# A change to a kernel

A Trainium2 kernel in Tile. Each change is traced through the code before it is run; then its result is given, and at the end why.

## The inputs

From the reference program:

~~~python
D_MODEL = 1024
BATCH = 1
SEQ = 512
DEPTH = 2
DEC_BATCH = 8
DEC_SEQ = 1
PAST_LEN = 1024
PAGE_SIZE = 128
N_A_LAYERS = DEPTH // 2
N_B_LAYERS = DEPTH - N_A_LAYERS
HG_HEADS = 8
HG_DK = D_MODEL // HG_HEADS
HG_DV = D_MODEL // HG_HEADS
HG_CHUNK = 64
N_Q_HEADS = 16
N_KV_HEADS = 4
GROUP = N_Q_HEADS // N_KV_HEADS
HEAD_DIM = D_MODEL // N_Q_HEADS
WINDOW = 128
D_FF = 4 * D_MODEL
ROPE_THETA = 10000.0
EPS = 1e-6
ATTN_SCALE = 1.0 / math.sqrt(HEAD_DIM)
kernel_name = "yoco_hgrn2_swa_sink_decoder_step"
F32 = jnp.float32
_drawn_inputs = setup_inputs
def setup_inputs(seed: int = 0) -> dict:
    key = jax.random.key(seed)
    ks = jax.random.split(key, 32)
    n = lambda k, shape, s: jax.random.normal(k, shape, dtype=F32) * s
    D = D_MODEL
    return {
        "x_prompt": n(ks[0], (BATCH, SEQ, D), 1.0),
        "x_sample": n(ks[1], (DEC_BATCH, DEC_SEQ, D), 1.0),
        "c_prompt": n(ks[2], (BATCH, D), 1.0),
        "c_sample": n(ks[3], (DEC_BATCH, D), 1.0),
        "state_hgrn": n(ks[4], (N_A_LAYERS, DEC_BATCH, HG_HEADS, HG_DK, HG_DV), 0.3),
        "cache_k": n(ks[5], (DEC_BATCH, WINDOW, N_KV_HEADS, HEAD_DIM), 1.0),
        "cache_v": n(ks[6], (DEC_BATCH, WINDOW, N_KV_HEADS, HEAD_DIM), 1.0),
        "w_ada": n(ks[7], (DEPTH, D, 6 * D), 0.5 * D ** -0.5),
        "b_ada": n(ks[8], (DEPTH, 6 * D), 0.02),
        "norm1_g": 1.0 + n(ks[9], (DEPTH, D), 0.02),
        "norm2_g": 1.0 + n(ks[10], (DEPTH, D), 0.02),
        "hg_w_in": n(ks[11], (N_A_LAYERS, D, 4 * D), D ** -0.5),
        "hg_w_out": n(ks[12], (N_A_LAYERS, D, D), D ** -0.5),
        "hg_lower_bounds": n(ks[13], (N_A_LAYERS, D), 0.1),
        "hg_gn_g": 1.0 + n(ks[14], (N_A_LAYERS, HG_DV), 0.02),
        "kv_w_ada": n(ks[15], (D, 2 * D), 0.5 * D ** -0.5),
        "kv_b_ada": n(ks[16], (2 * D,), 0.02),
        "kv_norm_g": 1.0 + n(ks[17], (D,), 0.02),
        "w_kv": n(ks[18], (D, 2 * N_KV_HEADS * HEAD_DIM), D ** -0.5),
        "k_norm_g": 1.0 + n(ks[19], (HEAD_DIM,), 0.02),
        "w_q": n(ks[20], (N_B_LAYERS, D, N_Q_HEADS * HEAD_DIM), D ** -0.5),
        "q_norm_g": 1.0 + n(ks[21], (N_B_LAYERS, HEAD_DIM), 0.02),
        "sinks": n(ks[22], (N_B_LAYERS, N_Q_HEADS), 0.5),
        "w_o": n(ks[23], (N_B_LAYERS, N_Q_HEADS * HEAD_DIM, D), (N_Q_HEADS * HEAD_DIM) ** -0.5),
        "w_up": n(ks[24], (DEPTH, D, D_FF), D ** -0.5),
        "w_down": n(ks[25], (DEPTH, D_FF, D), D_FF ** -0.5),
    }
def setup_inputs(seed=0):
    import zlib
    import numpy as np
    out = dict(_drawn_inputs(seed))
    spreads = {}
    factors = {'norm1_g': 2.794,
     'norm2_g': 4.55,
     'hg_gn_g': 8.0,
     'kv_norm_g': 8.929,
     'k_norm_g': 7.855,
     'q_norm_g': 64.0,
     'sinks': 64.0,
     'kv_b_ada': 2.837}
    for name, (base, spread) in spreads.items():
        noise = np.random.default_rng([zlib.crc32(name.encode()), seed]).standard_normal(out[name].shape)
        drawn = base * np.exp(spread * noise) if base else spread * noise
        out[name] = __import__('jax').numpy.asarray(drawn.astype(out[name].dtype))
    for name, factor in factors.items():
        out[name] = (out[name] * factor).astype(out[name].dtype)
    return out
~~~

## The kernel

This version passes the check below.

~~~python
from contextlib import ExitStack
import concourse.bass as bass
import concourse.tile as tile
from concourse import mybir
from concourse.masks import make_identity
from concourse._compat import with_exitstack
F32 = mybir.dt.float32
F32R = mybir.dt.float32r
U32 = mybir.dt.uint32
AF = mybir.ActivationFunctionType
ALU = mybir.AluOpType
AX = mybir.AxisListType
P = 128
D = 1024
KT = D // P
L = 512
NS = 8
T = L + NS
HEADS = 8
NB = L // P
FF = 4096
NQ, NKV, HD = 16, 4, 64
GROUP = NQ // NKV
EPS = 1e-6
SCALE = 0.125
LEVELS = (1, 2, 4, 8, 16)
WB = 4
PRIO = 400
HALVES = ((0, 256), (256, 520))
SH1, SC1, G1, SH2, SC2, G2 = range(6)
KVSH, KVSC = 12, 13
def _ap(base, offset, dims):
    return bass.AP(base.tensor, base.offset + offset, [list(base.ap[0])] + [list(d) for d in dims])
@with_exitstack
def yoco_kernel(ctx: ExitStack, tc: tile.TileContext, I, O, dbg=None):
    nc = tc.nc
    pe, dve, act, pool, sp = nc.tensor, nc.vector, nc.scalar, nc.gpsimd, nc.sync
    def open_pool(stack, name, bufs=1, psum=False):
        if psum:
            return stack.enter_context(tc.tile_pool(name=name, bufs=bufs, space=bass.MemoryType.PSUM))
        return stack.enter_context(tc.tile_pool(name=name, bufs=bufs))
    cst = open_pool(ctx, "cst")
    wp = open_pool(ctx, "wp", 2)
    actp = open_pool(ctx, "actp")
    tmp = open_pool(ctx, "tmp", 4)
    adas = {}
    mmp = open_pool(ctx, "mmp", 4, psum=True)
    psp = open_pool(ctx, "psp", 4, psum=True)
    def ps():
        return psp.tile([P, 512], F32, name="ps")
    def mmt():
        return mmp.tile([P, 512], F32, name="mm")
    def dump(name, ap):
        if dbg is not None and name in dbg:
            sp.dma_start(out=dbg[name], in_=ap)
    ident = cst.tile([P, P], F32, name="ident")
    make_identity(nc, ident)
    ones = cst.tile([P, P], F32, name="ones")
    pool.memset(ones, 1.0)
    X = cst.tile([P, KT, T], F32, name="X")
    MOD = cst.tile([P, 14, KT, 9], F32, name="MOD")
    cT = cst.tile([P, KT, 32], F32, name="cT")
    BT = cst.tile([P, 112], F32, name="BT")
    GT = cst.tile([P, 49], F32, name="GT")
    lbt = cst.tile([P, 2, KT], F32, name="lbt")
    acc = cst.tile([P, 5 * P], F32, name="acc")
    pool.memset(acc[:, T:], 0.0)
    pool.memset(cT, 0.0)
    expo = cst.tile([P, 8], F32, name="expo")
    pool.memset(expo, -0.5)
    N1 = [GT[:, 8 * l:8 * l + 8] for l in range(2)]
    N2 = [GT[:, 16 + 8 * l:24 + 8 * l] for l in range(2)]
    KVN = GT[:, 32:40]
    GN = GT[:, 48:49]
    def bc(ap, axis, n):
        a = ap.unsqueeze(axis)
        s = list(a.shape)
        s[axis] = n
        return a.broadcast_to(s)
    def ada(vec, half):
        if vec < 12:
            src = I["w_ada"][vec // 6, :, (vec % 6) * D + half * 512:(vec % 6) * D + half * 512 + 512]
        else:
            src = I["kv_w_ada"][:, (vec - 12) * D + half * 512:(vec - 12) * D + half * 512 + 512]
        src = src.rearrange("(r k p) f -> r p k f", p=P, k=4)
        acc_ps = ps()
        for r in range(2):
            wt = adas["p"].tile([P, 4, 512], F32, name="adaw")
            sp.dma_start(out=wt, in_=src[r])
            for kk in range(4):
                pe.matmul(acc_ps[32 * kk:32 * kk + 32, :], cT[:, 4 * r + kk, :], wt[:, kk, :],
                          start=(r == 0), stop=(r == 1))
        sb = tmp.tile([P, 512], F32, name="adasb", bufs=1)
        act.copy(sb, acc_ps)
        tp = ps()
        for t in range(4):
            pe.transpose(out=tp[:, t * P:(t + 1) * P], in_=sb[:, t * P:(t + 1) * P], identity=ident)
        red = tmp.tile([P, 4, 9], F32, name="adared", bufs=1)
        dve.tensor_reduce(red, tp.rearrange("p (t g j) -> p t j g", t=4, g=4)[:, :, 0:9, :], axis=AX.X, op=ALU.add)
        ks = slice(half * 4, half * 4 + 4)
        b = BT[:, vec * 8 + half * 4:vec * 8 + half * 4 + 4]
        dst = MOD[:, vec, ks, :]
        dve.tensor_tensor(dst, red, bc(b, 2, 9), ALU.add)
        g = {SC1: N1[0], SC2: N2[0], 6 + SC1: N1[1], 6 + SC2: N2[1], KVSC: KVN}.get(vec)
        if g is not None:
            dve.scalar_tensor_tensor(dst, dst, 1.0, bc(g[:, ks], 2, 9), ALU.add, ALU.mult)
    def square_acc(j, h):
        a, b = HALVES[h]
        if j == 0:
            act.activation(acc[:, a:b], X[:, 0, a:b], AF.Square)
        else:
            sq = tmp.tile([P, 264], F32, name="sq", tag="t")
            act.activation(sq[:, 0:b - a], X[:, j, a:b], AF.Square)
            dve.tensor_tensor(acc[:, a:b], acc[:, a:b], sq[:, 0:b - a], ALU.add)
    def rstd_bcast(h):
        a, b = HALVES[h]
        t0, nt = ((0, 2), (2, 3))[h]
        pm = ps()
        for t in range(nt):
            pe.matmul(pm[:, t:t + 1], acc[:, (t0 + t) * P:(t0 + t + 1) * P], ones[:, 0:1], start=True, stop=True)
        rs = tmp.tile([P, 2, 3], F32, name="rs", bufs=2)
        dve.tensor_scalar(rs[:, 0, 0:nt], pm[:, 0:nt], 1.0 / D, EPS, ALU.mult, ALU.add)
        pool.tensor_tensor(rs[:, 1, 0:nt], rs[:, 0, 0:nt], expo[:, 0:nt], ALU.pow)
        dg = tmp.tile([P, 3, P], F32, name="dg", bufs=1)
        dve.tensor_tensor(dg[:, 0:nt], bc(ident, 1, nt), bc(rs[:, 1, 0:nt], 2, P), ALU.mult)
        rb = ps()
        pe.matmul(rb[:, 0:b - a], ones, dg.rearrange("p a b -> p (a b)")[:, 0:b - a], start=True, stop=True)
        return rb[:, 0:b - a]
    def split_into(dst_hi, dst_lo, src, lo_eng=None):
        act.copy(dst_hi, src)
        (lo_eng or dve).tensor_tensor(dst_lo, src, dst_hi.bitcast(F32), ALU.subtract)
    def modulate(A, rb, h, va, vb):
        a = HALVES[h][0]
        for j in range(KT):
            t = tmp.tile([P, 264], F32, name="h0", tag="t")[:, 0:256]
            dve.scalar_tensor_tensor(t, X[:, j, a:a + 256], MOD[:, va, j, 8:9], rb[:, 0:256], ALU.mult, ALU.mult)
            hi = A[:, 0, j, a:a + 256]
            act.activation(hi, t, AF.Identity, bias=MOD[:, vb, j, 8:9])
            dve.scalar_tensor_tensor(A[:, 1, j, a:a + 256], t, MOD[:, vb, j, 8:9], hi.bitcast(F32),
                                     ALU.add, ALU.subtract)
            if h and j == 0:
                hs = tmp.tile([P, KT, NS], F32, name="hs", bufs=1)
                dve.tensor_tensor(hs, X[:, :, L:T], MOD[:, va, :, 0:NS], ALU.mult)
                dve.tensor_tensor(hs, hs, bc(rb[:, 256:264], 1, KT), ALU.mult)
                dve.tensor_tensor(hs, hs, MOD[:, vb, :, 0:NS], ALU.add)
                split_into(A[:, 0, :, L:T], A[:, 1, :, L:T], hs)
    def new_A():
        return actp.tile([P, 2, KT, T], F32R, name="A")
    def load_w(src):
        nk, cols = src.shape[0] // P, src.shape[1]
        raw = wp.tile([P, 2048], F32, name="wraw")[:, 0:nk * cols].rearrange("p (k f) -> p k f", k=nk)
        sp.dma_start(out=raw, in_=src.rearrange("(k p) f -> p k f", p=P))
        return raw
    def split_w(raw, lo_eng=None):
        nk, cols = raw.shape[1], raw.shape[2]
        w = wp.tile([P, 2, 1024], F32R, name="wsp", bufs=WB)[:, :, 0:nk * cols]
        w = w.rearrange("p s (k f) -> p s k f", k=nk)
        split_into(w[:, 0], w[:, 1], raw, lo_eng)
        return w
    def mm_half(w, A, h, k0=0):
        a, b = HALVES[h]
        nk = w.shape[2]
        m = mmt()
        for k in range(nk):
            for wi, ai in ((0, 0), (0, 1), (1, 0)):
                pe.matmul(m[:, 0:b - a], w[:, wi, k, :], A[:, ai, k0 + k, a:b],
                          start=(k == 0 and wi == 0 and ai == 0), stop=(k == nk - 1 and wi == 1))
        return m[:, 0:b - a]
    def residual(m, j, h, vg):
        a = HALVES[h][0]
        xv = X[:, j, a:a + 256]
        dve.scalar_tensor_tensor(xv, m[:, 0:256], MOD[:, vg, j, 8:9], xv, ALU.mult, ALU.add)
        if h:
            t = tmp.tile([P, NS], F32, name="xst")
            dve.tensor_tensor(t, m[:, 256:264], MOD[:, vg, j, 0:NS], ALU.mult)
            dve.tensor_tensor(X[:, j, L:T], X[:, j, L:T], t, ALU.add)
    def project(wsrc, A, vg, k0=0, nk=KT, by_half=False, lo_eng=None, after=None):
        for hs in (((0,), (1,)) if by_half else ((0, 1),)):
            for s in range(4):
                raw = load_w(wsrc[k0 * P:(k0 + nk) * P, s * 256:(s + 1) * 256])
                for f in range(2):
                    w = split_w(raw[:, :, f * P:(f + 1) * P], lo_eng)
                    for h in hs:
                        residual(mm_half(w, A, h, k0), 2 * s + f, h, vg)
                        if after:
                            after(2 * s + f, h)
    def mlp(l, A, up, fill, after):
        U = {}
        def up_chunk(c):
            u = up.tile([P, 2, KT, T], F32R, name="u")
            for s in range(4):
                raw = load_w(I["w_up"][l, :, c * D + s * 256:c * D + (s + 1) * 256])
                for f in range(2):
                    w = split_w(raw[:, :, f * P:(f + 1) * P])
                    j = 2 * s + f
                    for h in range(2):
                        a, b = HALVES[h]
                        m = mm_half(w, A, h)
                        r = tmp.tile([P, 264], F32, name="rl", tag="t")[:, 0:b - a]
                        act.activation(r, m, AF.Relu)
                        dve.tensor_tensor(r, r, r, ALU.mult)
                        split_into(u[:, 0, j, a:b], u[:, 1, j, a:b], r)
                if fill:
                    ada(*fill.pop(0))
            U[c] = u
        def down_chunk(c):
            project(I["w_down"][l, c * D:(c + 1) * D, :], U.pop(c), 6 * l + G2, by_half=(c == 3 and l == 0),
                    after=after if c == 3 else None)
        up_chunk(0)
        for c in range(1, 4):
            up_chunk(c)
            down_chunk(c - 1)
        down_chunk(3)
    stA = ctx.enter_context(ExitStack())
    adas["p"] = open_pool(stA, "adaA", 1)
    with ExitStack() as st:
        sup = open_pool(st, "sup")
        keep = adas["p"]
        adas["p"] = open_pool(st, "adaS", 5)
        C = sup.tile([72, P], F32, name="C")
        sp.dma_start(out=C[0:64, :], in_=I["c_sample"].rearrange("j (k p) -> (j k) p", p=P))
        sp.dma_start(out=C[64:72, :], in_=I["c_prompt"].rearrange("j (k p) -> (j k) p", p=P))
        sig = sup.tile([72, P], F32, name="sig")
        act.activation(sig, C, AF.Sigmoid)
        dve.tensor_tensor(sig, sig, C, ALU.mult)
        p0 = ps()
        pe.transpose(out=p0[:, 0:72], in_=sig, identity=ident[0:72, 0:72])
        dve.tensor_copy(cT[:, :, 0:9], p0[:, 0:72].rearrange("p (j k) -> p k j", k=KT))
        BR = sup.tile([112, P], F32, name="BR")
        sp.dma_start(out=BR[0:96, :], in_=I["b_ada"].rearrange("l (r p) -> (l r) p", p=P))
        sp.dma_start(out=BR[96:112, :], in_=I["kv_b_ada"].rearrange("(r p) -> r p", p=P))
        GR = sup.tile([49, P], F32, name="GR")
        for r0, n in ((0, "norm1_g"), (16, "norm2_g"), (40, "hg_lower_bounds"), (48, "hg_gn_g")):
            src = I[n].rearrange("l (r p) -> (l r) p", p=P)
            sp.dma_start(out=GR[r0:r0 + src.shape[0], :], in_=src)
        sp.dma_start(out=GR[32:40, :], in_=I["kv_norm_g"].rearrange("(r p) -> r p", p=P))
        p1 = ps()
        pe.transpose(out=p1[:, 0:112], in_=BR, identity=ident[0:112, 0:112])
        pe.transpose(out=p1[:, 112:161], in_=GR, identity=ident[0:49, 0:49])
        dve.tensor_copy(BT, p1[:, 0:112])
        dve.tensor_copy(GT, p1[:, 112:161])
        for v in (SH1, SC1):
            ada(v, 0)
        xs = sup.tile([NS, D], F32, name="xs")
        sp.dma_start(out=xs, in_=I["x_sample"].rearrange("b t d -> (b t) d"))
        xt = sup.tile([P, NB, D], F32, name="xt")
        for n in range(NB):
            sp.dma_start(out=xt[:, n, :], in_=I["x_prompt"][0, n * P:(n + 1) * P, :])
        p2 = ps()
        for j in range(KT):
            pe.transpose(out=p2[:, j * NS:(j + 1) * NS], in_=xs[:, j * P:(j + 1) * P], identity=ident[0:NS, 0:NS])
        dve.tensor_copy(X[:, :, L:T], p2[:, 0:64].rearrange("p (j s) -> p j s", s=NS))
        for j in range(KT):
            pj = ps()
            for n in range(NB):
                pe.transpose(out=pj[:, n * P:(n + 1) * P], in_=xt[:, n, j * P:(j + 1) * P], identity=ident)
            dve.tensor_copy(X[:, j, 0:L], pj)
            for h in range(2):
                square_acc(j, h)
        for v in (SH1, SC1):
            ada(v, 1)
        lraw = GT[:, 40:48]
        lm = sup.tile([P, 4, KT], F32, name="lm")
        dve.tensor_copy(lm[:, 0], lraw)
        dve.tensor_tensor(lm[:, 1], lraw, lm[:, 0], ALU.subtract)
        act.activation(lm[:, 1], lm[:, 1], AF.Exp)
        dve.reciprocal(lm[:, 2], lm[:, 1])
        dve.tensor_tensor(lm[:, 3], lm[:, 1], lm[:, 2], ALU.mult)
        dve.tensor_tensor(lbt[:, 0], lm[:, 3], lm[:, 3], ALU.subtract)
        dve.tensor_scalar(lbt[:, 1], lbt[:, 0], -1.0, 1.0, ALU.mult, ALU.add)
        adas["p"] = keep
    A = new_A()
    for h in range(2):
        modulate(A, rstd_bcast(h), h, SC1, SH1)
    dump("X0", X)
    with ExitStack() as st:
        hg = open_pool(st, "hg")
        hg2 = open_pool(st, "hg2", 2)
        o32 = hg.tile([P, HEADS, T], F32, name="o32")
        masks = hg.tile([P, len(LEVELS), P], F32, name="masks")
        sp.dma_start(out=masks, in_=I["hg_masks"].rearrange("l s t -> s l t"))
        masks_u = masks.bitcast(U32)
        dlt = hg.tile([P, 10], F32, name="dlt")
        sp.dma_start(out=dlt, in_=I["hg_delta"])
        smps = [hg.tile([P, 3, 4, 32], F32, name=f"smp{i}") for i in range(2)]
        for t in smps:
            pool.memset(t, 0.0)
        fss = [hg.tile([P, 2, NS], F32, name=f"fs{i}") for i in range(2)]
        win = I["hg_w_in"][0]
        def proj(grp, head, act_A):
            w = split_w(load_w(win[:, grp * D + head * P:grp * D + (head + 1) * P]), pool)
            for h in range(2):
                yield HALVES[h], mm_half(w, act_A, h)
        def proj_head(hd):
            KQ = hg2.tile([P, 2, T], F32, name="KQ")
            E = hg2.tile([P, 2, T], F32, name="E")
            V = hg2.tile([P, T], F32, name="V")
            pool.memset(E[:, 0, 0:L], 1.0)
            for (a, b), m in proj(1, hd, A):
                with tc.high_priority(offset=PRIO):
                    s = hg2.tile([P, 264], F32, name="sg")[:, 0:b - a]
                    act.activation(s, m, AF.Sigmoid)
                    dve.tensor_scalar(E[:, 1, a:b], s, lbt[:, 1, hd:hd + 1], lbt[:, 0, hd:hd + 1], ALU.mult, ALU.add)
                    dve.tensor_scalar(KQ[:, 0, a:b], E[:, 1, a:b], -1.0, 1.0, ALU.mult, ALU.add)
            for (a, b), m in proj(0, hd, A):
                with tc.high_priority(offset=PRIO):
                    s = hg2.tile([P, 264], F32, name="sg")[:, 0:b - a]
                    act.activation(s, m, AF.Sigmoid)
                    dve.tensor_tensor(KQ[:, 1, a:b], m, s, ALU.mult)
            for (a, b), m in proj(2, hd, A):
                with tc.high_priority(offset=PRIO):
                    act.copy(V[:, a:b], m)
            i, smp, fs = hd % 2, smps[hd // 2 % 2], fss[hd // 2 % 2]
            pool.tensor_copy(smp[:, 0:2, i, 0:NS], KQ[:, :, L:T])
            pool.tensor_copy(smp[:, 2, i, 0:NS], V[:, L:T])
            pool.tensor_copy(fs[:, i, :], E[:, 1, L:T])
            return KQ, E, V
        def gram(lhs, rhs):
            g = ps()
            for c in range(NB):
                pe.matmul(g[:, c * P:(c + 1) * P], lhs[:, c * P:(c + 1) * P], rhs[:, c * P:(c + 1) * P],
                          start=True, stop=True)
            return g.rearrange("p (c t) -> p c t", c=NB)
        def scan_head(h, KQ, E, V):
            att = hg2.tile([P, NB, P], F32, name="att")
            vT = ps()
            for c in range(NB):
                pe.transpose(out=vT[:, c * P:(c + 1) * P], in_=V[:, c * P:(c + 1) * P], identity=ident)
            vts = hg2.tile([P, L], F32, name="vts", bufs=1)
            act.copy(vts, vT)
            g = gram(KQ[:, 0, :], KQ[:, 1, :])
            dve.tensor_tensor(att, g, bc(ident, 1, NB), ALU.mult)
            big = {}
            for li, m in enumerate((1, 2, 4, 8, 16, 32, 64)):
                nb = L // (2 * m)
                dims = [[2 * m, nb], [T + m, 2], [1, m]]
                QK = hg2.tile([P, L], F32, name="QK", bufs=3)
                dve.tensor_tensor(_ap(QK, 0, [[2 * m, nb], [m, 2], [1, m]]), _ap(KQ, 0, dims), _ap(E, 0, dims), ALU.mult)
                tot = _ap(E, T + 2 * m - 1, [[2 * m, nb], [-m, 2], [0, m]])
                dve.tensor_tensor(_ap(E, 0, dims), _ap(E, 0, dims), tot, ALU.mult)
                if m <= 16:
                    g = gram(QK, QK)
                    dve.copy_predicated(att, bc(masks_u[:, li, :], 1, NB), g)
                else:
                    big[m] = QK
            g = ps()
            for c in range(NB):
                q = big[64][:, c * P:(c + 1) * P]
                pe.matmul(g[0:64, c * 64:(c + 1) * 64], q[:, 0:64], q[:, 64:128], start=True, stop=True)
            for c in range(NB):
                for b in range(2):
                    q = big[32][:, c * P + 64 * b:c * P + 64 * b + 64]
                    pe.matmul(g[64 * b:64 * b + 32, 256 + c * 32:256 + (c + 1) * 32], q[:, 0:32], q[:, 32:64],
                              start=True, stop=True)
            act.copy(att[0:64, :, 64:128], g[0:64, 0:256].rearrange("p (c t) -> p c t", c=NB))
            for b in range(2):
                act.copy(att[64 * b:64 * b + 32, :, 64 * b + 32:64 * b + 64],
                         g[64 * b:64 * b + 32, 256:384].rearrange("p (c t) -> p c t", c=NB))
            dve.tensor_tensor(KQ[:, :, 0:L], KQ[:, :, 0:L], E[:, :, 0:L], ALU.mult)
            kT = ps()
            for c in range(NB):
                pe.transpose(out=kT[:, c * P:(c + 1) * P], in_=KQ[:, 0, c * P:(c + 1) * P], identity=ident)
            kts = hg2.tile([P, L], F32, name="kts", bufs=1)
            act.copy(kts, kT)
            kv = ps()
            for c in range(NB):
                pe.matmul(kv[:, c * P:(c + 1) * P], kts[:, c * P:(c + 1) * P], vts[:, c * P:(c + 1) * P],
                          start=True, stop=True)
            S = hg2.tile([P, NB, P], F32, name="S", bufs=1)
            act.copy(S[:, 0], kv[:, 0:P])
            for c in range(1, NB):
                dve.scalar_tensor_tensor(S[:, c], S[:, c - 1], E[:, 1, c * P + P - 1:c * P + P], kv[:, c * P:(c + 1) * P],
                                         ALU.mult, ALU.add)
            sp.dma_start(out=O["hg_p"][0, 0, h], in_=S[:, NB - 1])
            po = ps()
            for c in range(NB):
                cs = slice(c * P, (c + 1) * P)
                pe.matmul(po[:, cs], att[:, c, :], vts[:, cs], start=True, stop=(c == 0))
                if c:
                    pe.matmul(po[:, cs], KQ[:, 1, cs], S[:, c - 1], start=False, stop=True)
            sq = hg2.tile([P, NB, P], F32, name="osq", bufs=1)
            act.activation(sq, po.rearrange("p (c v) -> p c v", c=NB), AF.Square)
            ms = hg2.tile([P, NB], F32, name="oms")
            dve.tensor_reduce(ms, sq, axis=AX.X, op=ALU.add)
            dve.tensor_scalar(ms, ms, 1.0 / P, EPS, ALU.mult, ALU.add)
            pool.tensor_tensor(ms, ms, expo[:, 0:NB], ALU.pow)
            dve.tensor_tensor(sq, po.rearrange("p (c v) -> p c v", c=NB), bc(ms, 2, P), ALU.mult)
            pt = ps()
            for c in range(NB):
                pe.transpose(out=pt[:, c * P:(c + 1) * P], in_=sq[:, c, :], identity=ident)
            act.activation(o32[:, h, 0:L], pt, AF.Copy, scale=GN)
        def sample_pair(p):
            smp, fs = smps[p % 2], fss[p % 2]
            S = hg.tile([P, 2, NS, P], F32, name="Ss")
            for i in range(2):
                sp.dma_start(out=S[:, i], in_=I["state_hgrn"][0, :, 2 * p + i].rearrange("b d v -> d b v"))
            tp = ps()
            pe.transpose(out=tp[:, 0:P], in_=smp[:, 0].rearrange("p a b -> p (a b)"), identity=ident)
            pe.transpose(out=tp[:, P:2 * P], in_=smp[:, 2].rearrange("p a b -> p (a b)"), identity=ident)
            kT = hg2.tile([P, 2, P], F32, name="skT", bufs=1)
            dve.tensor_tensor(kT, bc(tp[:, 0:P], 1, 2), bc(dlt[:, 8:10], 2, P), ALU.mult)
            vx = hg2.tile([P, NS, P], F32, name="vx", bufs=1)
            dve.tensor_tensor(vx, bc(tp[:, P:2 * P], 1, NS), bc(dlt[:, 0:8], 2, P), ALU.mult)
            for i in range(2):
                pool.tensor_tensor(S[:, i], S[:, i], bc(fs[:, i], 2, P), ALU.mult)
                for b in range(2):
                    kv = ps()
                    pe.matmul(kv, kT[:, i, :], vx[:, 4 * b:4 * b + 4, :], start=True, stop=True)
                    sv = S[:, i, 4 * b:4 * b + 4, :]
                    dve.tensor_tensor(sv, sv, kv.rearrange("p (b v) -> p b v", b=4), ALU.add)
                sp.dma_start(out=O["hg_s"][0, :, 2 * p + i].rearrange("b d v -> d b v"), in_=S[:, i])
            oo = hg2.tile([P, NS, P], F32, name="vx", bufs=1)[0:64]
            for b in range(2):
                po = ps()
                for i in range(2):
                    pe.matmul(po[32 * i:32 * i + 32, :], smp[:, 1, i, :], S[:, i, 4 * b:4 * b + 4, :], start=True, stop=True)
                dve.tensor_tensor(oo[:, 4 * b:4 * b + 4, :], po[0:64, :].rearrange("p (b v) -> p b v", b=4),
                                  bc(dlt[0:64, 4 * b:4 * b + 4], 2, P), ALU.mult)
            od = hg2.tile([64, P], F32, name="od", bufs=1)
            dve.tensor_reduce(od, oo.rearrange("p b v -> p v b"), axis=AX.X, op=ALU.add)
            sq = hg2.tile([64, P], F32, name="odq", bufs=1)
            ms = hg2.tile([64, 1], F32, name="odm")
            act.activation(sq, od, AF.Square, accum_out=ms)
            dve.tensor_scalar(ms, ms, 1.0 / P, EPS, ALU.mult, ALU.add)
            pool.tensor_tensor(ms, ms, expo[0:64, 0:1], ALU.pow)
            dve.tensor_scalar(od, od, ms, None, ALU.mult)
            pt = ps()
            pe.transpose(out=pt[:, 0:64], in_=od, identity=ident[0:64, 0:64])
            act.activation(o32[:, 2 * p:2 * p + 2, L:T], pt[:, 0:64].rearrange("p (i r) -> p i r", i=2)[:, :, 0:NS],
                           AF.Copy, scale=GN)
        fillA = [(v, h) for v in (G1, SH2, SC2) for h in range(2)]
        for hd in range(HEADS):
            c = proj_head(hd)
            scan_head(hd, *c)
            if hd % 2:
                sample_pair(hd // 2)
            if hd > 1:
                ada(*fillA.pop(0))
        dump("o32", o32)
        for hd in range(HEADS):
            for (a, b), m in proj(3, hd, A):
                s = hg2.tile([P, 264], F32, name="sg")[:, 0:b - a]
                act.activation(s, m, AF.Sigmoid)
                dve.tensor_tensor(s, m, s, ALU.mult)
                pool.tensor_tensor(o32[:, hd, a:b], o32[:, hd, a:b], s, ALU.mult)
        A = new_A()
        for j in range(HEADS):
            split_into(A[:, 0, j, :], A[:, 1, j, :], o32[:, j, :])
        project(I["hg_w_out"][0], A, G1, by_half=True, after=square_acc)
    stA.close()
    dump("X1", X)
    with ExitStack() as st:
        up = open_pool(st, "up0", 2)
        adas["p"] = open_pool(st, "adaB", 2)
        A = new_A()
        for h in range(2):
            modulate(A, rstd_bcast(h), h, SC2, SH2)
        fill = [(v, h) for v in (G2, KVSC, KVSH, 6 + SC1, 6 + SH1, 6 + G1, 6 + SC2, 6 + SH2) for h in range(2)]
        mlp(0, A, up, fill, square_acc)
        for h in range(2):
            ada(6 + G2, h)
    dump("X2", X)
    with ExitStack() as st:
        at = open_pool(st, "at")
        at2 = open_pool(st, "at2", 2)
        A = new_A()
        A2 = at.tile([P, 2, KT, T], F32R, name="A2")
        for h in range(2):
            rb = rstd_bcast(h)
            modulate(A, rb, h, KVSC, KVSH)
            modulate(A2, rb, h, 6 + SC1, 6 + SH1)
        rope = at.tile([P, 2, 2, 5, HD], F32, name="rope")
        sp.dma_start(out=rope[:, 0], in_=I["rope"].rearrange("c (n p) d -> p c n d", p=P))
        amask = at.tile([P, 3, P], F32, name="amask")
        sp.dma_start(out=amask, in_=I["att_masks"].rearrange("c s t -> s c t"))
        gkq = at.tile([P, 2, HD], F32, name="gkq")
        sp.dma_start(out=gkq[:, 0], in_=I["k_norm_g"].partition_broadcast(P))
        sp.dma_start(out=gkq[:, 1], in_=I["q_norm_g"][0].partition_broadcast(P))
        snk = at.tile([P, NQ], F32, name="snk")
        sp.dma_start(out=snk, in_=I["sinks"][0].partition_broadcast(P))
        H2 = HD // 2
        for c in (1, 0):
            g = gkq[:, c]
            pool.tensor_tensor(rope[:, c, 0], rope[:, 0, 0], bc(g, 1, 5), ALU.mult)
            for z in range(2):
                pool.tensor_tensor(rope[:, c, 1, :, z * H2:(z + 1) * H2], rope[:, 0, 1, :, z * H2:(z + 1) * H2],
                                   bc(g[:, (1 - z) * H2:(2 - z) * H2], 1, 5), ALU.mult)
        def head_rms(src, nr, tag):
            s3 = src.rearrange("p (h d) -> p h d", d=HD)
            sq = at2.tile([P, 256], F32, name="hsq", bufs=1)
            sqv = sq[0:nr].rearrange("p (h d) -> p h d", d=HD)
            act.activation(sqv, s3, AF.Square)
            ms = at2.tile([P, 4], F32, name=tag, bufs=4)
            m = ms[0:nr]
            dve.tensor_reduce(m, sqv, axis=AX.X, op=ALU.add)
            dve.tensor_scalar(m, m, 1.0 / HD, EPS, ALU.mult, ALU.add)
            pool.tensor_tensor(m, m, expo[0:nr, 0:4], ALU.pow)
            return m
        def rotate(src, nr, which, n, dst):
            s3 = src.rearrange("p (h d) -> p h d", d=HD)
            sw = at2.tile([P, 256], F32, name="hsw", bufs=1)[0:nr]
            dve.tensor_tensor(sw.rearrange("p (h c d) -> p h c d", c=2, d=H2),
                              _ap(src, H2, [[HD, 4], [-H2, 2], [1, H2]]),
                              bc(rope[0:nr, which, 1, n].rearrange("p (c d) -> p c d", c=2), 1, 4), ALU.mult)
            dve.tensor_tensor(dst, s3, bc(rope[0:nr, which, 0, n], 1, 4), ALU.mult)
            pool.tensor_tensor(dst, dst, sw.rearrange("p (h d) -> p h d", d=HD), ALU.add)
        def load_tok_w(src):
            raw = load_w(src)
            return [split_w(raw[:, 4 * q:4 * q + 4]) for q in range(2)]
        def tok_proj(A, w, n):
            nr = P if n < NB else NS
            cs = slice(n * P, n * P + nr)
            m = ps()
            for k in range(KT):
                for ai, wi in ((0, 0), (0, 1), (1, 0)):
                    pe.matmul(m[0:nr, 0:256], A[:, ai, k, cs], w[k // 4][:, wi, k % 4, :],
                              start=(k == 0 and ai == 0 and wi == 0), stop=(k == KT - 1 and ai == 1))
            return m[0:nr, 0:256]
        Kt = at.tile([P, 5, NKV, HD], F32, name="Kt")
        Vt = at.tile([P, 5, NKV, HD], F32, name="Vt")
        for half in range(2):
            w = load_tok_w(I["w_kv"][:, half * 256:(half + 1) * 256])
            for n in range(5):
                nr = P if n < NB else NS
                m = tok_proj(A, w, n)
                if half:
                    act.copy(Vt[0:nr, n], m.rearrange("p (h d) -> p h d", d=HD))
                else:
                    rs = head_rms(m, nr, "krs")
                    rotate(m, nr, 0, n, Kt[0:nr, n])
                    pool.tensor_tensor(Kt[0:nr, n], Kt[0:nr, n], bc(rs, 2, HD), ALU.mult)
        sp.dma_start(out=O["k_p"][0], in_=Kt[:, 3])
        sp.dma_start(out=O["v_p"][0], in_=Vt[:, 3])
        dump("Kt", Kt)
        dump("Vt", Vt)
        A = new_A()
        kzs = [at.tile([P, 2, 2, L], F32R, name=f"kz{i}") for i in range(2)]
        for kz in kzs:
            pool.memset(kz.bitcast(F32), 0.0)
        def keys(kvh):
            kz = kzs[kvh % 2]
            tp = ps()
            for n in range(NB):
                kd = at2.tile([P, 2, HD], F32, name="kd", bufs=1)
                pool.tensor_copy(kd, bc(Kt[:, n, kvh], 1, 2))
                pe.transpose(out=tp[:, n * P:(n + 1) * P], in_=kd.rearrange("p a d -> p (a d)"), identity=ident)
            for e in range(2):
                r = slice(64 * e, 64 * e + 64)
                split_into(kz[r, 0, e], kz[r, 1, e], tp[r, :])
        def queries(kvh, n, w):
            m = tok_proj(A2, w, n)
            rs = head_rms(m, P, "qrs")
            qt = at2.tile([P, GROUP, HD], F32, name="qt")
            rotate(m, P, 1, n, qt)
            return rs, qt
        def scores(kvh, n, rs, qt):
            kz = kzs[kvh % 2]
            tp = ps()
            for hp in range(2):
                pe.transpose(out=tp[:, hp * P:(hp + 1) * P], in_=qt[:, 2 * hp:2 * hp + 2].rearrange("p a d -> p (a d)"),
                             identity=ident)
            qT = at2.tile([P, 2, 256], F32R, name="qT")
            split_into(qT[:, 0], qT[:, 1], tp[:, 0:256])
            sc = at2.tile([P, GROUP, P], F32, name="sc")
            k0 = max(0, n - 1) * P
            wd = (n + 1) * P - k0
            for hp in range(2):
                gv = mmt()[:, 0:2 * wd].rearrange("p (e t) -> p e t", e=2)
                for i, (qi, ki) in enumerate(((0, 0), (0, 1), (1, 0))):
                    pe.matmul(gv, qT[:, qi, hp * P:(hp + 1) * P], kz[:, ki, :, k0:k0 + wd],
                              start=(i == 0), stop=(i == 2))
                sv = sc[:, 2 * hp:2 * hp + 2, :]
                if n:
                    act.copy(sv, gv[:, :, P:2 * P])
                    dve.copy_predicated(sv, bc(amask[:, 0].bitcast(U32), 1, 2), gv[:, :, 0:P])
                else:
                    dve.tensor_tensor(sv, gv, bc(amask[:, 2], 1, 2), ALU.add)
            hs = slice(GROUP * kvh, GROUP * (kvh + 1))
            mx = at2.tile([P, 5, GROUP], F32, name="mx", bufs=3)
            dve.tensor_scalar(mx[:, 4], rs, SCALE, None, ALU.mult)
            dve.reduce_max(mx[:, 0], sc, axis=AX.X)
            dve.tensor_tensor(mx[:, 0], mx[:, 0], mx[:, 4], ALU.mult)
            dve.tensor_tensor(mx[:, 0], mx[:, 0], snk[:, hs], ALU.max)
            dve.tensor_scalar(mx[:, 1], mx[:, 0], -1.0, None, ALU.mult)
            dve.tensor_tensor(mx[:, 2], snk[:, hs], mx[:, 0], ALU.subtract)
            act.activation(mx[:, 2], mx[:, 2], AF.Exp)
            for h in range(GROUP):
                act.activation(sc[:, h], sc[:, h], AF.Exp, scale=mx[:, 4, h:h + 1], bias=mx[:, 1, h:h + 1],
                               accum_out=mx[:, 3, h:h + 1])
            dve.tensor_tensor(mx[:, 3], mx[:, 3], mx[:, 2], ALU.add)
            dve.reciprocal(mx[:, 3], mx[:, 3])
            pool.tensor_tensor(sc, sc, bc(mx[:, 3], 2, P), ALU.mult)
            return sc
        def values(kvh, n, sc):
            pt = ps()
            for h in range(GROUP):
                pe.transpose(out=pt[:, h * P:(h + 1) * P], in_=sc[:, h], identity=ident)
            ptv = pt.rearrange("p (h t) -> p h t", h=GROUP)
            pc = at2.tile([P, 2, GROUP, P], F32, name="pc")
            dve.tensor_tensor(pc[:, 1], ptv, bc(amask[:, 1], 1, GROUP), ALU.mult)
            if n:
                dve.tensor_tensor(pc[:, 0], ptv, pc[:, 1], ALU.subtract)
            po = ps()
            for e in range(2):
                for b in ((0, 1) if n else (1,)):
                    pe.matmul(po[64 * e:64 * e + 64, 0:256], Vt[:, n - 1 + b, kvh, :], pc[:, b, e::2, :],
                              start=(b == 0 or n == 0), stop=(b == 1))
            pov = po[:, 0:256].rearrange("p (g t) -> p g t", g=2)
            ts = slice(n * P, (n + 1) * P)
            split_into(A[:, 0, 2 * kvh:2 * kvh + 2, ts], A[:, 1, 2 * kvh:2 * kvh + 2, ts], pov)
        qz = at.tile([P, NS, 32], F32, name="qz")
        pool.memset(qz, 0.0)
        snks = at.tile([P, 2], F32, name="snks")
        pool.memset(snks, 0.0)
        for b4 in range(4):
            sp.dma_start(out=snks[32 * b4:32 * b4 + 8, :], in_=I["sinks"][0].rearrange("(v r) -> r v", r=8))
        def sample_attention(kvp, qs):
            hs = slice(2 * kvp, 2 * kvp + 2)
            def window(cache, new, out):
                dst = at.tile([P, NS, P], F32, name="win")
                sp.dma_start(out=dst[0:P - 1].rearrange("p b (h d) -> p b h d", h=2),
                             in_=I[cache].rearrange("b j h d -> j b h d")[1:P, :, hs])
                sp.dma_start(out=dst[P - 1:P], in_=new[0:NS, 4, hs].rearrange("p h d -> p (h d)"))
                sp.dma_start(out=O[out].rearrange("b j h d -> j b h d")[:, :, hs],
                             in_=dst.rearrange("p b (h d) -> p b h d", h=2))
                return dst
            Ks = window("cache_k", Kt, "k_s")
            tp = ps()
            for g in range(GROUP):
                pe.transpose(out=tp[:, g * NS:(g + 1) * NS], in_=qs[:, g].rearrange("p c d -> p (c d)"),
                             identity=ident[0:NS, 0:NS])
            for c in range(2):
                r = slice(64 * c, 64 * c + 64)
                act.copy(qz[r, :, 4 * c:4 * c + 4], tp[r, 0:32].rearrange("p (g b) -> p b g", b=NS))
            sc = at2.tile([P, 4, P], F32, name="sc")[:, 0:2]
            g = ps()
            for bq in range(2):
                kT = ps()
                for b4 in range(4):
                    pe.transpose(out=kT[:, b4 * P:(b4 + 1) * P], in_=Ks[:, 4 * bq + b4, :], identity=ident)
                kTs = at2.tile([P, 4, P], F32, name="sc")
                act.copy(kTs, kT.rearrange("p (b t) -> p b t", b=4))
                for b4 in range(4):
                    pe.matmul(g[32 * b4:32 * b4 + 32, bq * P:(bq + 1) * P], qz[:, 4 * bq + b4, :], kTs[:, b4, :],
                              start=True, stop=True)
            act.copy(sc, g[:, 0:2 * P].rearrange("p (s t) -> p s t", s=2))
            mx = at2.tile([P, 4, 2], F32, name="smx")
            sk = snks[:, kvp:kvp + 1].broadcast_to([P, 2])
            dve.reduce_max(mx[:, 0], sc, axis=AX.X)
            dve.scalar_tensor_tensor(mx[:, 0], mx[:, 0], SCALE, sk, ALU.mult, ALU.max)
            dve.tensor_scalar(mx[:, 1], mx[:, 0], -1.0, None, ALU.mult)
            dve.tensor_tensor(mx[:, 2], sk, mx[:, 0], ALU.subtract)
            act.activation(mx[:, 2], mx[:, 2], AF.Exp)
            for h in range(2):
                act.activation(sc[:, h], sc[:, h], AF.Exp, scale=SCALE, bias=mx[:, 1, h:h + 1],
                               accum_out=mx[:, 3, h:h + 1])
            dve.tensor_tensor(mx[:, 3], mx[:, 3], mx[:, 2], ALU.add)
            dve.reciprocal(mx[:, 3], mx[:, 3])
            dve.tensor_tensor(sc, sc, bc(mx[:, 3], 2, P), ALU.mult)
            pt = ps()
            for h in range(2):
                pe.transpose(out=pt[:, h * P:(h + 1) * P], in_=sc[:, h], identity=ident)
            Vs = window("cache_v", Vt, "v_s")
            pts = at2.tile([P, 4, P], F32, name="sc")[:, 0:2]
            act.copy(pts, pt[:, 0:2 * P].rearrange("p (s t) -> p s t", s=2))
            po = ps()
            pov = po[:, 0:32].rearrange("p (f b) -> p f b", b=NS)
            for b in range(NS):
                for c in range(2):
                    col = 32 * (b % 4) + 4 * c
                    for e in range(2):
                        pe.matmul(pov[64 * e:64 * e + 64, 2 * c:2 * c + 2, b], Vs[:, b, c * HD:(c + 1) * HD],
                                  pts[:, b // 4, col + e:col + 4:2], start=True, stop=True)
            fs = slice(4 * kvp, 4 * kvp + 4)
            split_into(A[:, 0, fs, L:T], A[:, 1, fs, L:T], pov)
        def sample_queries(kvh, w, qs):
            m = tok_proj(A2, w, 4)
            rs = head_rms(m, NS, "qrs")
            t = at2.tile([P, GROUP, HD], F32, name="qt")[0:NS]
            rotate(m, NS, 1, 4, t)
            pool.tensor_tensor(qs[:, :, kvh % 2, :], t, bc(rs, 2, HD), ALU.mult)
        steps = [(kvh, n) for kvh in range(NKV) for n in range(NB)]
        q, p = {}, {}
        for i in range(len(steps) + 2):
            if i < len(steps):
                kvh, n = steps[i]
                if n == 0:
                    w = load_tok_w(I["w_q"][0, :, kvh * 256:(kvh + 1) * 256])
                    keys(kvh)
                    if kvh % 2 == 0:
                        qs = at.tile([NS, GROUP, 2, HD], F32, name="qs")
                q[i] = queries(kvh, n, w)
                if n == NB - 1:
                    sample_queries(kvh, w, qs)
            if 1 <= i <= len(steps):
                p[i - 1] = scores(*steps[i - 1], *q.pop(i - 1))
            if i >= 2:
                values(*steps[i - 2], p.pop(i - 2))
            if i < len(steps) and n == NB - 1 and kvh % 2:
                sample_attention(kvh // 2, qs)
        project(I["w_o"][0], A, 6 + G1, 0, 6)
        project(I["w_o"][0], A, 6 + G1, 6, 2, by_half=True, after=square_acc)
    dump("X3", X)
    with ExitStack() as st:
        up = open_pool(st, "up1", 2)
        yp = open_pool(st, "yp", 2)
        A = new_A()
        for h in range(2):
            modulate(A, rstd_bcast(h), h, 6 + SC2, 6 + SH2)
        ypr = O["y_p"][0].rearrange("(n p) d -> p n d", p=P)
        ysr = O["y_s"].rearrange("b t d -> (b t) d")
        def store(j, h):
            t = ps()
            y = yp.tile([P, 2, P], F32, name="y")
            for n in range(2):
                pe.transpose(out=t[:, n * P:(n + 1) * P], in_=X[:, j, (2 * h + n) * P:(2 * h + n + 1) * P], identity=ident)
            act.copy(y, t[:, 0:256].rearrange("p (n f) -> p n f", n=2))
            sp.dma_start(out=ypr[:, 2 * h:2 * h + 2, j * P:(j + 1) * P], in_=y)
            if h:
                pe.transpose(out=t[0:NS, 256:384], in_=X[:, j, L:T], identity=ident)
                ys = yp.tile([NS, P], F32, name="ys")
                act.copy(ys, t[0:NS, 256:384])
                sp.dma_start(out=ysr[:, j * P:(j + 1) * P], in_=ys)
        mlp(1, A, up, [], store)
_INS = ['x_prompt', 'x_sample', 'c_prompt', 'c_sample', 'state_hgrn', 'cache_k', 'cache_v',
        'w_ada', 'b_ada', 'norm1_g', 'norm2_g', 'hg_w_in', 'hg_w_out', 'hg_lower_bounds', 'hg_gn_g',
        'kv_w_ada', 'kv_b_ada', 'kv_norm_g', 'w_kv', 'k_norm_g', 'w_q', 'q_norm_g', 'sinks', 'w_o',
        'w_up', 'w_down']
_OUTS = [('y_p', (1, 512, 1024)), ('y_s', (8, 1, 1024)), ('hg_p', (1, 1, 8, 128, 128)),
         ('k_p', (1, 128, 4, 64)), ('v_p', (1, 128, 4, 64)), ('hg_s', (1, 8, 8, 128, 128)),
         ('k_s', (8, 128, 4, 64)), ('v_s', (8, 128, 4, 64))]
def _constants():
    import numpy as np
    f = np.float32
    i = np.arange(P)
    masks = np.stack([(i[:, None] // (2 * m) == i[None, :] // (2 * m)) & (i[:, None] % (2 * m) < m)
                      & (i[None, :] % (2 * m) >= m) for m in LEVELS]).astype(f)
    delta = np.zeros((P, 10), f)
    for r in range(P):
        if r % 32 < 8:
            delta[r, r % 32] = 1.0
            if r < 64:
                delta[r, 8 + r // 32] = 1.0
    half = HD // 2
    inv = f(10000.0) ** (-np.arange(half, dtype=f) / f(half))
    pos = np.concatenate([np.arange(L), np.full(P, 1024)]).astype(f)
    ang = pos[:, None] * inv[None, :]
    cos, sin = np.cos(ang), np.sin(ang)
    rope = np.stack([np.concatenate([cos, cos], 1), np.concatenate([-sin, sin], 1)]).astype(f)
    prev = (i[None, :] > i[:, None]).astype(f)
    cur = (i[:, None] <= i[None, :]).astype(f)
    neg = np.where(i[None, :] <= i[:, None], f(0), f(-1e30)).astype(f)
    return {"hg_masks": masks, "hg_delta": delta, "rope": rope, "att_masks": np.stack([prev, cur, neg])}
def kernel(**inputs):
    import numpy as _np
    import concourse.bacc as _bacc
    import concourse.tile as _tile
    from concourse import mybir as _mybir
    from concourse.bass_utils import run_bass_kernel_spmd as _run
    nc = _bacc.Bacc("TRN2", target_bir_lowering=False, num_devices=1)
    arrays, I, O = {}, {}, {}
    data = {n: _np.ascontiguousarray(inputs[n]) for n in _INS}
    data.update(_constants())
    for name, a in data.items():
        arrays[f"in_{name}_dram"] = a
        I[name] = nc.dram_tensor(f"in_{name}_dram", a.shape, _mybir.dt.from_np(a.dtype), kind="ExternalInput").ap()
    for name, shape in _OUTS:
        O[name] = nc.dram_tensor(f"out_{name}_dram", shape, F32, kind="ExternalOutput").ap()
    with _tile.TileContext(nc) as tc:
        yoco_kernel(tc, I, O)
    r = _run(nc, [arrays], core_ids=[0])
    return tuple(r.results[0][f"out_{name}_dram"] for name, _ in _OUTS)
~~~

## The check

Each version is built for the chip and then run in the instruction-level simulator with its race detector on. The run must end, and the outputs must be finite and agree with the reference within bounds. A version can fail by a data race, a semaphore race, a deadlock, NaN or inf, wrong values, a read of memory that it has not written, or a refusal by the build. The simulator fills memory that was never written with NaN and refuses most reads of bytes that still belong to an earlier tile. Tile gives a tile its slot at its first write; tiles of one tag take their slots in the order in which the code first writes them, while other ready work may be reordered; a deadlock over slots is found when the kernel is built.

## Change 1, to the kernel above

~~~diff
--- before.py
+++ after.py
@@ -41,7 +41,6 @@
         return stack.enter_context(tc.tile_pool(name=name, bufs=bufs))
     cst = open_pool(ctx, "cst")
     wp = open_pool(ctx, "wp", 2)
-    actp = open_pool(ctx, "actp")
     tmp = open_pool(ctx, "tmp", 4)
     adas = {}
     mmp = open_pool(ctx, "mmp", 4, psum=True)
@@ -58,6 +57,7 @@
     ones = cst.tile([P, P], F32, name="ones")
     pool.memset(ones, 1.0)
     X = cst.tile([P, KT, T], F32, name="X")
+    A = cst.tile([P, 2, KT, T], F32R, name="A")
     MOD = cst.tile([P, 14, KT, 9], F32, name="MOD")
     cT = cst.tile([P, KT, 32], F32, name="cT")
     BT = cst.tile([P, 112], F32, name="BT")
@@ -144,8 +144,8 @@
                 dve.tensor_tensor(hs, hs, bc(rb[:, 256:264], 1, KT), ALU.mult)
                 dve.tensor_tensor(hs, hs, MOD[:, vb, :, 0:NS], ALU.add)
                 split_into(A[:, 0, :, L:T], A[:, 1, :, L:T], hs)
-    def new_A():
-        return actp.tile([P, 2, KT, T], F32R, name="A")
+    def norm_modulate(h, va, vb):
+        modulate(A, rstd_bcast(h), h, va, vb)
     def load_w(src):
         nk, cols = src.shape[0] // P, src.shape[1]
         raw = wp.tile([P, 2048], F32, name="wraw")[:, 0:nk * cols].rearrange("p (k f) -> p k f", k=nk)
@@ -174,7 +174,7 @@
             t = tmp.tile([P, NS], F32, name="xst")
             dve.tensor_tensor(t, m[:, 256:264], MOD[:, vg, j, 0:NS], ALU.mult)
             dve.tensor_tensor(X[:, j, L:T], X[:, j, L:T], t, ALU.add)
-    def project(wsrc, A, vg, k0=0, nk=KT, by_half=False, lo_eng=None, after=None):
+    def project(wsrc, A, vg, k0=0, nk=KT, by_half=False, lo_eng=None, after=None, done=None):
         for hs in (((0,), (1,)) if by_half else ((0, 1),)):
             for s in range(4):
                 raw = load_w(wsrc[k0 * P:(k0 + nk) * P, s * 256:(s + 1) * 256])
@@ -184,7 +184,9 @@
                         residual(mm_half(w, A, h, k0), 2 * s + f, h, vg)
                         if after:
                             after(2 * s + f, h)
-    def mlp(l, A, up, fill, after):
+            if done:
+                done(hs[-1])
+    def mlp(l, up, fill, after, done=None):
         U = {}
         def up_chunk(c):
             u = up.tile([P, 2, KT, T], F32R, name="u")
@@ -205,7 +207,7 @@
             U[c] = u
         def down_chunk(c):
             project(I["w_down"][l, c * D:(c + 1) * D, :], U.pop(c), 6 * l + G2, by_half=(c == 3 and l == 0),
-                    after=after if c == 3 else None)
+                    after=after if c == 3 else None, done=done if c == 3 else None)
         up_chunk(0)
         for c in range(1, 4):
             up_chunk(c)
@@ -269,9 +271,8 @@
         dve.tensor_tensor(lbt[:, 0], lm[:, 3], lm[:, 3], ALU.subtract)
         dve.tensor_scalar(lbt[:, 1], lbt[:, 0], -1.0, 1.0, ALU.mult, ALU.add)
         adas["p"] = keep
-    A = new_A()
     for h in range(2):
-        modulate(A, rstd_bcast(h), h, SC1, SH1)
+        norm_modulate(h, SC1, SH1)
     dump("X0", X)
     with ExitStack() as st:
         hg = open_pool(st, "hg")
@@ -443,32 +444,27 @@
                 act.activation(s, m, AF.Sigmoid)
                 dve.tensor_tensor(s, m, s, ALU.mult)
                 pool.tensor_tensor(o32[:, hd, a:b], o32[:, hd, a:b], s, ALU.mult)
-        A = new_A()
         for j in range(HEADS):
             split_into(A[:, 0, j, :], A[:, 1, j, :], o32[:, j, :])
-        project(I["hg_w_out"][0], A, G1, by_half=True, after=square_acc)
+        project(I["hg_w_out"][0], A, G1, by_half=True, after=square_acc, done=lambda h: norm_modulate(h, SC2, SH2))
     stA.close()
     dump("X1", X)
+    rbs = acc[:, 0:T]
     with ExitStack() as st:
         up = open_pool(st, "up0", 2)
         adas["p"] = open_pool(st, "adaB", 2)
-        A = new_A()
-        for h in range(2):
-            modulate(A, rstd_bcast(h), h, SC2, SH2)
-        fill = [(v, h) for v in (G2, KVSC, KVSH, 6 + SC1, 6 + SH1, 6 + G1, 6 + SC2, 6 + SH2) for h in range(2)]
-        mlp(0, A, up, fill, square_acc)
-        for h in range(2):
-            ada(6 + G2, h)
+        fill = [(v, h) for v in (G2, KVSC, KVSH, 6 + SC1, 6 + SH1, 6 + G1, 6 + SC2, 6 + SH2, 6 + G2) for h in range(2)]
+        def kv_norm(h):
+            a, b = HALVES[h]
+            rb = rstd_bcast(h)
+            act.copy(rbs[:, a:b], rb)
+            modulate(A, rb, h, KVSC, KVSH)
+        mlp(0, up, fill, square_acc, kv_norm)
     dump("X2", X)
     with ExitStack() as st:
         at = open_pool(st, "at")
         at2 = open_pool(st, "at2", 2)
-        A = new_A()
         A2 = at.tile([P, 2, KT, T], F32R, name="A2")
-        for h in range(2):
-            rb = rstd_bcast(h)
-            modulate(A, rb, h, KVSC, KVSH)
-            modulate(A2, rb, h, 6 + SC1, 6 + SH1)
         rope = at.tile([P, 2, 2, 5, HD], F32, name="rope")
         sp.dma_start(out=rope[:, 0], in_=I["rope"].rearrange("c (n p) d -> p c n d", p=P))
         amask = at.tile([P, 3, P], F32, name="amask")
@@ -533,7 +529,8 @@
         sp.dma_start(out=O["v_p"][0], in_=Vt[:, 3])
         dump("Kt", Kt)
         dump("Vt", Vt)
-        A = new_A()
+        for h in range(2):
+            modulate(A2, rbs[:, HALVES[h][0]:HALVES[h][1]], h, 6 + SC1, 6 + SH1)
         kzs = [at.tile([P, 2, 2, L], F32R, name=f"kz{i}") for i in range(2)]
         for kz in kzs:
             pool.memset(kz.bitcast(F32), 0.0)
@@ -699,14 +696,12 @@
             if i < len(steps) and n == NB - 1 and kvh % 2:
                 sample_attention(kvh // 2, qs)
         project(I["w_o"][0], A, 6 + G1, 0, 6)
-        project(I["w_o"][0], A, 6 + G1, 6, 2, by_half=True, after=square_acc)
+        project(I["w_o"][0], A, 6 + G1, 6, 2, by_half=True, after=square_acc,
+                done=lambda h: norm_modulate(h, 6 + SC2, 6 + SH2))
     dump("X3", X)
     with ExitStack() as st:
         up = open_pool(st, "up1", 2)
         yp = open_pool(st, "yp", 2)
-        A = new_A()
-        for h in range(2):
-            modulate(A, rstd_bcast(h), h, 6 + SC2, 6 + SH2)
         ypr = O["y_p"][0].rearrange("(n p) d -> p n d", p=P)
         ysr = O["y_s"].rearrange("b t d -> (b t) d")
         def store(j, h):
@@ -721,7 +716,7 @@
                 ys = yp.tile([NS, P], F32, name="ys")
                 act.copy(ys, t[0:NS, 256:384])
                 sp.dma_start(out=ysr[:, j * P:(j + 1) * P], in_=ys)
-        mlp(1, A, up, [], store)
+        mlp(1, up, [], store)
 _INS = ['x_prompt', 'x_sample', 'c_prompt', 'c_sample', 'state_hgrn', 'cache_k', 'cache_v',
         'w_ada', 'b_ada', 'norm1_g', 'norm2_g', 'hg_w_in', 'hg_w_out', 'hg_lower_bounds', 'hg_gn_g',
         'kv_w_ada', 'kv_b_ada', 'kv_norm_g', 'w_kv', 'k_norm_g', 'w_q', 'q_norm_g', 'sinks', 'w_o',
~~~

### Trace

1. The hunks, in order.
   - Pool `actp` goes.
   - `A = cst.tile([P, 2, KT, T], F32R, name="A")` is added, one permanent tile.
   - `new_A` goes. `norm_modulate(h, va, vb)` arrives, using the closure `A`, PSUM tag `ps`, and `tmp` tags `rs`, `dg`, `t`, `hs`.
   - `project` gains `done`, called once per entry of the `hs` loop.
   - `mlp` loses its parameter `A`, gains `done`, and forwards it for `c == 3`.
   - The first normalisation calls `norm_modulate`.
   - The HGRN output writes into the same `A`. The normalisation for MLP 0 moves into `project`'s `done`.
   - `rbs = acc[:, 0:T]` is new. `fill` gets a ninth vector, `6 + G2`, and the explicit loop `for h in range(2): ada(6 + G2, h)` is removed. `kv_norm` is passed to `mlp`.
   - The KV modulation leaves the attention block. The `A2` modulation moves after the K/V loop and reads `rbs`.
   - The `w_o` projection gets a `done` for MLP 1. The last block drops its modulation.

2. Space. `A` takes 2 * 8 * 520 * 4 = 33280 bytes per partition. It had that size with one buffer in `actp`, and now has it in `cst`. Growth is zero and no other tile is added, so the budget is unmoved.

3. Names. Does any function still bind a different `A`? `up_chunk` calls `mm_half(w, A, h)`, and with the parameter gone this is the kernel-level `A`. `project` keeps its own parameter `A`, but `norm_modulate` is defined outside it and sees the closure. `proj(..., A)`, `values` and `sample_attention` also see the single tile. No inner function assigns `A`, so no name is unbound.

4. `done` after `hg_w_out`. With `by_half=True`, `hs` is `(0,)` then `(1,)`, so `done(0)` follows eight `residual(..., 0, G1)` calls and eight `square_acc(j, 0)`. `norm_modulate(0, SC2, SH2)` writes `A[:, :, :, 0:256]`. Half 1's matmuls read `A[:, ai, k0 + k, 256:520]`, which is disjoint. Half 0's matmuls are earlier in the code, and Tile generates the write-after-read waits from its access history. The `MOD` entries come from `fillA`: 3 vectors * 2 halves = 6 items, popped for `hd` 2 to 7, six pops. All are written before the call.

5. `acc` read and overwritten by `kv_norm`. At h=0 `rstd_bcast` reads `acc[:, 0:256]` as two blocks, then `act.copy(rbs[:, 0:256], rb)` overwrites those columns. At h=1 blocks 2, 3 and 4 cover `acc[:, 256:640]`. Columns 256:520 were last written by `square_acc(j, 1)`, and 520:640 hold the zeros of `pool.memset(acc[:, T:], 0.0)`. The copy to `rbs[:, 256:520]` leaves the zero tail alone. Does half 0's broadcast survive until `A2` is made? Half 1's `square_acc` touches only 256:520, and the next writer of 0:256 is `square_acc` in the second `w_o` projection, after `modulate(A2, ...)`. The values hold.

6. Operands of the moved `A2` modulation. `rb` is now an SBUF slice. `dve.scalar_tensor_tensor(t, X[...], MOD[...], rb[:, 0:256], ...)` has two SBUF inputs, both starting at partition 0, so the quadrant hazard of VectorE does not arise. `bc(rb[:, 256:264], 1, KT)` lies inside the 264-wide half. `X` is not changed between `kv_norm` and this place; its next writer is `residual` in the `w_o` projection.

7. `A` in MLP 0 and attention. `kv_norm(0)` is reached in `down_chunk(3)`, after `up_chunk(3)` has issued its reads of `A`; `down_chunk` reads `u`. `tok_proj(A, w, n)` in the K/V loop reads `A` before `values` overwrites it. In `w_o`, the first `project` (k-tiles 0 to 5) reads both halves before the second begins, so `done(0)` there overwrites columns that no later matmul reads as attention output. These reuses are all tracked accesses to one tile.

8. The `fill` list. Is the removed loop really covered? The list holds (G2, KVSC, KVSH, 6+SC1, 6+SH1, 6+G1, 6+SC2, 6+SH2, 6+G2), 9 vectors * 2 halves = 18 items. The only consumer is

   `if fill:` / `ada(*fill.pop(0))`

   which stands inside `for s in range(4)` of `up_chunk`, outside `for f`. `up_chunk` is called for c = 0, 1, 2, 3. Trips:
   - c=0 pops items 0 to 3: G2 and KVSC, both halves.
   - c=1 pops items 4 to 7: KVSH and 6+SC1.
   - c=2 pops items 8 to 11: 6+SH1 and 6+G1.
   - c=3 pops items 12 to 15: 6+SC2 and 6+SH2.

   That is 16 pops. Items 16 and 17, `(11, 0)` and `(11, 1)`, remain. After `mlp(0, ...)` nothing drains `fill`, and `mlp(1, up, [], store)` gets an empty list.

9. Who else writes `MOD[:, 11]`? `MOD` is written only by `ada` through `dst = MOD[:, vec, ks, :]`. The other `ada` calls are SH1 and SC1 at the start, and `fillA`. There is no memset of `MOD`. Vector 11 is therefore never written, on any schedule.

10. Who reads it? `mlp(1, ...)` calls `project(..., 6 * l + G2, ...)` with l=1, so `vg` = 11. The first trip, in `down_chunk(0)` after `up_chunk(1)`, is `residual(m, 0, 0, 11)`:

    `dve.scalar_tensor_tensor(xv, m[:, 0:256], MOD[:, vg, j, 8:9], xv, ALU.mult, ALU.add)`

    The scalar operand is 4 never-written bytes per partition. `cst` is the first pool and stays open, and `MOD` keeps its slot from its first write, so no other tile has lain there: the simulator's fill is NaN. The product spoils `X[:, 0, 0:256]`, and then `y_p`; at h=1 `MOD[:, 11, j, 0:8]` spoils `y_s`.

11. Build check. Other parts of `MOD` are written, so the tile has a slot, and the printed lines give no ground for a refusal before the run. The leftover items raise no Python error, since `if fill` only guards an empty list.

12. Weighing. The reuses of `A`, `acc` and the half-wise `done` calls close by disjoint columns and program order. The one fault is certain: 18 jobs against 16 slots, leaving the second layer's MLP gate unwritten. It is met as a read of unwritten SBUF in the first `residual` of MLP 1; NaN in the outputs would be its consequence. The forecast is failure by that read.

Verdict before the run: it reads memory that it has not written, or goes out of bounds (chance of passing: 2 in 100).

### Result

The version read memory that it had not written, or went out of bounds.

~~~text
RuntimeError: Attempt to read data for sbuf tensor MOD_79 (id: 10) accessed memory that's uninitialized
~~~

## Trying a fix

Steps 8 to 10 found this fault. The message's `MOD_79` (id: 10) is likely the tile `MOD`, whose vector 11 is unwritten because 18 jobs met 16 pops. The repair must run the two leftovers before MLP 1; a drain of `fill` after MLP 0 does so.

~~~diff
--- before.py
+++ after.py
@@ -461,4 +461,6 @@
             modulate(A, rb, h, KVSC, KVSH)
         mlp(0, up, fill, square_acc, kv_norm)
+        while fill:
+            ada(*fill.pop(0))
     dump("X2", X)
     with ExitStack() as st:
~~~

Items 16 and 17 now write both halves of `MOD[:, 11]` while `adaB` is still open, so 16 + 2 jobs cover the list. They stand where the removed loop stood, add no tile, and touch neither `acc` nor `A`. What remains open is whether the NaN read hid a fault in the half-wise normalisations or in `rbs`; disjoint columns and tracked accesses argue against one, so a pass is expected. Chance of passing: 93 in 100.

The patched version passed the check.

The run confirms that with the two leftovers drained nothing unwritten is read and the outputs agree; the patched version was not run on a chip. The patch cures the fault. It gives up placing vector 11's jobs inside `up_chunk`: they follow `mlp(0, ...)`, as before the change, and now also `kv_norm`; before the change they preceded the KV modulation. A drain in `mlp` before `down_chunk(3)` was another place. The forecast's "add no tile" is false: each `ada` call makes tiles, though of existing tags.

## Why change 1 failed

The deciding rule, that never-written memory may as a rule not be read, comes from the check and the message. Before the change, the explicit loop after `mlp(0, ...)` wrote vector 11 whatever the number of drain points, and `fill` held 8 * 2 = 16 entries for 16 trips. That the first `residual` of `mlp(1, ...)` was the first to meet it is likely. A chip would be harmed too (not run): layer 1's MLP gate would be whatever SBUF held, corrupting `y_p` and `y_s`.

The trace in hindsight. Step 8 decided it; steps 9 and 10 followed vector 11 to its reader. Recounts of the 33280 bytes and the six `fillA` pops agree. One side claim is false as worded, in step 6: "`X` is not changed between `kv_norm` and this place". After `kv_norm(0)`, half 1's `residual` calls of the same `project` still write `X[:, j, 256:512]` and `X[:, j, L:T]`; only the columns each half reads stay unchanged, so its conclusion holds. The first result settles that the build accepted the kernel and that the check stops at the read, before any NaN reaches an output. The patched version's pass bears out the weighing in step 12: the reuses of `A` and `acc` and the half-wise `done` calls, all left in place, passed with it. No step rested on left-out lines.

To carry over. When explicit calls are moved into a work list drained at fixed points, count entries against drain points and look for a final drain; an `if fill:` guard only covers an empty list and reports no leftovers. A leftover whose result nothing else writes is an unwritten operand for any later reader.
